# A change to a kernel

A Trainium2 kernel in raw Bass. Each change is traced through the code before it is run; then its result is given, and at the end why.

## The inputs

From the reference program:

~~~python
D_MODEL = 1024
BATCH = 1
SEQ = 256
DEPTH = 2
N_A = DEPTH // 2
N_B = DEPTH - N_A
GLA_HEADS = 4
GLA_QK = D_MODEL // 2
GLA_V = D_MODEL
GLA_HEAD_K = GLA_QK // GLA_HEADS
GLA_HEAD_V = GLA_V // GLA_HEADS
GATE_RANK = 16
GATE_TAU = 16.0
GLA_CHUNK = 64
GLA_IN = 2 * GLA_QK + 2 * GLA_V + GATE_RANK
SB_HEADS = 16
SB_HEAD_DIM = D_MODEL // SB_HEADS
BLOCK_Q = 128
D_FF = 4 * D_MODEL
DEEPNORM_ALPHA = (2.0 * DEPTH) ** 0.25
DEEPNORM_BETA = (8.0 * DEPTH) ** -0.25
LN_EPS = 1e-5
RMS_EPS = 1e-6
HEAD_DIM = 64
N_FOX_HEADS = D_MODEL // (2 * HEAD_DIM)
N_RET_HEADS = D_MODEL // (2 * HEAD_DIM)
FOX_WIDTH = N_FOX_HEADS * HEAD_DIM
RET_WIDTH = N_RET_HEADS * HEAD_DIM
MIX_WIDTH = FOX_WIDTH + RET_WIDTH
D_FF_2 = -(-8 * D_MODEL // (3 * 128)) * 128
CONV_WIDTH = 3
PLE_DIM = 256
Q_BLOCK = 128
RET_CHUNK = 128
ROPE_BASE = 10000.0
NORM_EPS = 1e-6
GN_EPS = 1e-5
IN_SIZES = (FOX_WIDTH, FOX_WIDTH, FOX_WIDTH, N_FOX_HEADS, RET_WIDTH, RET_WIDTH, RET_WIDTH, RET_WIDTH)
def setup_inputs(seed=0):
    out = dict(first_inputs(seed))
    for name, value in second_inputs(seed + 1).items():
        if name != "x":
            out[name + "_2"] = value
    return out
def setup_inputs(seed=0):
    import zlib
    import numpy as np
    out = dict(_drawn_inputs(seed))
    spreads = {}
    factors = {'gla_b_a': 4.48,
     'gla_norm_g': 8.0,
     'forget_bias_2': 25.52,
     'conv_b_2': 8.0,
     'ple_norm_w_2': 5.037}
    for name, (base, spread) in spreads.items():
        noise = np.random.default_rng([zlib.crc32(name.encode()), seed]).standard_normal(out[name].shape)
        drawn = base * np.exp(spread * noise) if base else spread * noise
        out[name] = __import__('jax').numpy.asarray(drawn.astype(out[name].dtype))
    for name, factor in factors.items():
        out[name] = (out[name] * factor).astype(out[name].dtype)
    return out
~~~

## The kernel

This version passes the check below. Parts that the changes do not touch are left out, as marked.

~~~python
import concourse.bass as bass
from concourse import mybir
from contextlib import ExitStack
import numpy as np
S = 256
D = 1024
NT = D // 128
FF = 4096
FF2 = 2816
DEPTH = 2
CW = 2048
N_UP = FF // 256
# ... lines 13 to 17 left out
GLA_H, SB_H, FOX_H, RET_H = 4, 16, 8, 8
# ... lines 19 to 27 left out
C_IN = [C_B2 + PER_B2 * n for n in range(DEPTH)]
# ... lines 29 to 33 left out
RAW, SPLIT = 6, 3
# ... lines 35 to 38 left out
PV = dict(ln_g=0, ln_b=32, b_a=64, gla_g=68, attn_w=70, ffn_w=86, ple_w=102, fin_w=118, conv_w=126,
          conv_b=126 + 6 * FT)
NPV = 126 + 8 * FT
CONST = dict(ident=0, ones=128, blk=384, tri=512, neg=640, scan=768, mask=1024, cos=1408, sin=1664, eps=1920, fold=1922)
NCONST = 1930
def build_program(nc, xT, xtok, lnp, wstream, wa1, wa2, wf, fbias, pT, params, consts, decay, out):
# ... lines 45 to 47 left out
    with ctx:
        def sb(name, shape, dt=f32):
            return ctx.enter_context(nc.sbuf_tensor(name, shape, dt))
        def sem(name):
            return ctx.enter_context(nc.semaphore(name))
        raw = sb("raw", [128, RAW, CW])
        whi = sb("whi", [128, SPLIT, CW], f32r)
        wlo = sb("wlo", [128, SPLIT, CW], f32r)
        hT = sb("hT", [128, NT, S])
        xs = sb("xs", [128, NT, 2, S], f32r)
        xhi, xlo = xs[:, :, 0, :], xs[:, :, 1, :]
# ... lines 59 to 68 left out
        pv = sb("pv", [128, NPV])
# ... lines 70 to 82 left out
        def par(name, i):
            return pv[:, PV[name] + i:PV[name] + i + 1]
# ... lines 85 to 95 left out
        yf, sqf, qf, kf, gf, hf = (flat(t) for t in (y, sq, qT, kT, gT, hT))
        wa2_sb = sqf[:, 1536:2048]
        rs = misc[:, 2048:3072]
        rs1 = misc[:, 2048:2304]
        dec = misc[:, 0:2048].rearrange("p (h s) -> p h s", h=RET_H)
        def wide(ap, n):
            return ap.unsqueeze(1).to_broadcast([ap.shape[0], n, ap.shape[1]])
        def pair(t, j):
            return t[:, 2 * j:2 * j + 2, :]
        def two(ap):
            return ap.rearrange("p (t s) -> p t s", t=2)
        acc = ctx.enter_context(nc.psum_tensor("acc", [128, NT, S], f32))
        ring = ctx.enter_context(nc.psum_tensor("ring", [128, 4, 512], f32))
        def bank(i):
            return ring[:, i, :]
        def acc_bank(i):
            return acc[:, 2 * i:2 * i + 2, :].rearrange("p t s -> p (t s)")
        def in_bank(j):
            return j if j < 4 else j % 2
        raw_in = [sem(f"raw_in{i}") for i in range(RAW)]
        hi_made, lo_made = sem("hi_made"), sem("lo_made")
        chunk_used = sem("chunk_used")
        gemm_free = sem("gemm_free")
        v_half = sem("v_half")
        const_in, wa1_in, par_in, dec_in, p_in = (sem(n) for n in ("const_in", "wa1_in", "par_in", "dec_in", "p_in"))
        x_in = [sem(f"x_in{q}") for q in range(4)]
        half_in, half_hi, half_lo = sem("half_in"), sem("half_hi"), sem("half_lo")
        zeros_made = sem("zeros_made")
        piece_in = [sem(f"piece_in{q}") for q in range(3)] + [raw_in[0]]
        piece_hi, piece_lo = sem("piece_hi"), sem("piece_lo")
        out_made, out_in = sem("out_made"), sem("out_in")
        acc_zero, acc_done, out_done = sem("acc_zero"), sem("acc_done"), sem("out_done")
        xh_made, x_made, h_made = sem("xh_made"), sem("x_made"), sem("h_made")
        y_made, mean_done, yc_made = sem("y_made"), sem("mean_done"), sem("yc_made")
        sq_made, var_done, rs_made = (sem(n) for n in ("sq_made", "var_done", "rs_made"))
        up_half, half_cross, half_sum, half_sq, half_hid = (sem("last_" + n) for n in ("up", "cross", "sum", "sq", "hi"))
        hid_cross, hid_sq, hid_hi, hid_lo = (sem(n) for n in ("hid_cross", "hid_sq", "hid_hi", "hid_lo"))
        a_cross, a_sum, g_cross, g_sum = (sem(n) for n in ("a_cross", "a_sum", "g_cross", "g_sum"))
        a_copied, conv_step, conv_made, gelu_made = (sem(n) for n in ("a_copied", "conv_step", "conv_made", "gelu_made"))
        prod_made, prod_hi, prod_lo = sem("prod_made"), sem("prod_hi"), sem("prod_lo")
        p_hi, p_lo, sig_made = sem("p_hi"), sem("p_lo"), sem("sig_made")
        wf_made, r_col_done, r_col_copied = sem("wf_made"), sem("r_col_done"), sem("r_col_copied")
        silu_made, sq_summed = sem("silu_made"), sem("sq_summed")
        z_scaled, gelu_scaled = sem("z_scaled"), sem("gelu_scaled")
        pick_made = sem("pick_made")
# ... lines 141 to 147 stand in the diff
             "a1_done", "a1_copied", "gate_done", "ln", "cum", "exp", "kend", "dec", "attd", "attc", "attm",
             "ktd", "ktc", "ud", "st", "od", "sq", "var", "rs"))
        signs_made = sem("signs_made")
        s_z, s_abs, s_ln, s_sp, s_hi, s_L, s_lw, s_w, s_wm, s_o = (sem("sb_" + n) for n in ("z", "abs", "ln", "sp", "hi", "L", "lw", "w", "wm", "o"))
        wf_in = sem("wf_in")
        f_part, f_copied = sem("fox_part"), sem("fox_copied")
        f_log, f_logit, f_ln, f_cum, f_z, f_mx, f_e, f_p, f_td, f_tc, f_o = (
            sem("fox_" + n) for n in ("log", "logit", "lnf", "cum", "z", "mx", "e", "p", "td", "tc", "o"))
        r_swap, r_rdy, r_s, r_m, r_o, r_vs, r_vc, r_sq, r_var, r_rs = (
            sem("ret_" + n) for n in ("swap", "rdy", "s", "m", "o", "vs", "vc", "sq", "var", "rs"))
        def tok(t, half):
            return slice(t * D + half * 512, t * D + half * 512 + 512)
        def ln_bank(n, t, half):
            return acc_bank(2 * t + half) if n % 2 else bank(2 * t + half)
        def turn_bank(n, t, half):
# ... lines 163 to 170 stand in the diff
            return slice(q * 512, q * 512 + 512)
        def half(i):
            return slice(i * 1024, i * 1024 + 1024)
        def gains(n):
            return kf if n == 2 else sqf
        def sb_bank(h):
            return acc_bank(2 + h % 2) if h // 2 % 2 else bank(2 + h % 2)
        class Own:
            def __init__(self, eng, s):
                self.eng, self.s, self.n = eng, s, 0
            def mark(self, ins):
                self.n += 1
                ins.then_inc(self.s, 1)
# ... lines 184 to 186 left out
            def sync(self, ins):
# ... lines 188 to 190 left out
        def _(sp):
# ... lines 192 to 197 left out
            with sp.Fori(1, N_CHUNKS // RAW) as m:
                for j in range(RAW):
                    sp.wait_ge(lo_made, m * RAW + (j + 1 - RAW))
                    sp.dma_start(raw[:, j, :], wstream[m * RAW + j]).then_inc(raw_in[j], 16)
            for c in range(N_CHUNKS // RAW * RAW, N_CHUNKS):
                sp.wait_ge(lo_made, c + 1 - RAW)
# ... lines 204 to 212 left out
        def split_hi(act, c, m=0, per=RAW):
# ... lines 214 to 216 left out
            if c >= SPLIT:
                act.wait_ge(chunk_used, m * per + (c - SPLIT + 1))
            act.copy(whi[:, c % SPLIT, :], raw[:, c % RAW, :]).then_inc(hi_made, 1)
        def split_lo(dve, c, m=0, per=RAW):
            if c >= N_CHUNKS:
                return
            dve.wait_ge(hi_made, m * per + (c + 1))
            if c >= SPLIT:
                dve.wait_ge(chunk_used, m * per + (c - SPLIT + 1))
            dve.tensor_tensor(wlo[:, c % SPLIT, :], raw[:, c % RAW, :], whi[:, c % SPLIT, :].bitcast(f32),
                              ALU.subtract).then_inc(lo_made, 1)
        @block.tensor
        def _(pe):
            def three(o, l1, l2, r1, r2, start, stop, **kw):
# ... lines 231 to 245 stand in the diff
                            mm = three(outs[t], wh[:, w], wl[:, w], xhi[:, k, :], xlo[:, k, :], k == 0 and t == 0,
                                       k == NT - 1, skip_group_check=True)
                    mm.then_inc(chunk_used, 1)
                    return
                for t in range(2):
                    if t and between is not None:
                        between()
                    for k in range(NT):
                        w = slice(k * 256 + t * 128, k * 256 + t * 128 + 128)
                        mm = three(outs[t], wh[:, w], wl[:, w], xhi[:, k, :], xlo[:, k, :], k == 0, k == NT - 1)
                mm.then_inc(chunk_used, 1)
            def rows_wide(c, b, second, ts=(0, 1), X=None, before_second_bank=None):
                wh, wl = whi[:, c % SPLIT, :], wlo[:, c % SPLIT, :]
                pe.wait_ge(lo_made, c + 1)
                for t in ts:
                    at = slice(t * 128, t * 128 + 128)
                    in_two = X is not None and t == 1 and second == 0
                    if X is not None:
                        pe.wait_ge(*((first_lo, 2) if in_two else (x_made, 4 * X + 2 * t + second + 1)))
                    if t and before_second_bank is not None:
                        pe.wait_ge(gemm_free, before_second_bank)
                    for i in range(4):
                        if in_two and i == 2:
                            pe.wait_ge(x_made, 4 * X + 3)
                        kk, w = 4 * second + i, slice(i * 512, i * 512 + 512)
                        mm = three(bank(b + t), xhi[:, kk, at], xlo[:, kk, at], wh[:, w], wl[:, w], kk == 0, kk == NT - 1,
                                   skip_group_check=True)
                    if second and t == 0:
                        mm.then_inc(v_half, 1)
                if 1 in ts:
                    mm.then_inc(chunk_used, 1)
# ... lines 277 to 298 left out
            def wide_gemm(c, b, x_need=None, mc=0, between=None, by_halves=False):
                pe.wait_ge(lo_made, mc + (c + 1))
                wh, wl = whi[:, c % SPLIT, :], wlo[:, c % SPLIT, :]
                order = ([(k, t) for k in range(NT) for t in range(2)] if x_need is not None else
                         [(k, t) for t in range(2) for k in range(NT)])
                for k, t in order:
                    if x_need is not None and k % 2 == 0 and t == 0:
                        pe.wait_ge(x_made, 4 * x_need + k // 2 + 1)
# ... lines 307 to 309 left out
                    pe.matmul(bank(b + t)[:, 0:256], wl[:, w], xhi[:, k, :], start=k == 0, stop=False,
                              skip_group_check=True)
# ... lines 312 to 315 left out
                mm.then_inc(chunk_used, 1)
            def wide_half(c, X, t):
                at = slice(t * 128, t * 128 + 128)
                if t == 0:
                    pe.wait_ge(lo_made, c + 1)
                wh, wl = whi[:, c % SPLIT, :], wlo[:, c % SPLIT, :]
                for k in range(NT):
                    if t == 1 and k == 0:
                        pe.wait_ge(first_lo, {2: 1, 5: 3}[X])
                    elif k % 4 == (2 if t == 1 and k < 4 else 0):
                        pe.wait_ge(x_made, 4 * X + 2 * t + k // 4 + 1)
                    for f in range(2):
                        w, o = slice(k * 256 + f * 128, k * 256 + f * 128 + 128), two(bank(f))
                        pe.matmul(o[:, 0, at], wl[:, w], xhi[:, k, at], start=t == 0 and k == 0, stop=False,
                                  skip_group_check=True)
                        mm = pe.matmul(o[:, :, at], wh[:, w], xs[:, k, :, at], start=False, stop=k == NT - 1,
# ... lines 332 to 337 stand in the diff
                    w = slice(k * D + half * 512, k * D + half * 512 + 512)
                    at = slice(t * 128, t * 128 + 128)
                    pe.matmul(o, l1[:, k, at], wh[:, w], start=first and k == 0, stop=False, skip_group_check=True)
                    pe.matmul(o, l1[:, k, at], wl[:, w], start=False, stop=False, skip_group_check=True)
                    mm = pe.matmul(o, l2[:, k, at], wh[:, w], start=False, stop=last and k == 1, skip_group_check=True)
                return mm
            def busy(o, n):
                for _ in range(n):
                    pe.matmul(o, ident, cosT, start=True, stop=True, skip_group_check=True)
            def turn(n, t, src):
                for half in range(2):
                    in_two = n < 3 and t == 1 and half == 0
                    pe.wait_ge(*((first_h, n + 1) if in_two else (ln_h, 4 * n + 2 * t + half + 1)))
                    for f in range(4):
                        if in_two and f == 2:
                            mm.then_inc(first_T, 1)
                            pe.wait_ge(ln_h, 4 * n + 2 * t + half + 1)
                        at = t * D + half * 512 + f * 128
                        to = acc_bank(1) if in_two and f >= 2 else turn_bank(n, t, half)
                        mm = pe.transpose(to[:, f * 128:f * 128 + 128], src[:, at:at + 128], ident)
                    mm.then_inc(ln_T, 1)
            def last_two(n, a, b, src, early):
# ... lines 360 to 362 left out
                yield
                for half in range(2):
                    rows_half(n, cb, 0, half, *xb, False, True).then_inc(ln_acc, 1)
                for half in range(2):
                    mm = rows_half(n, ca, 1, half, *xa, False, False)
                mm.then_inc(chunk_used, 1)
                rows_half(n, cb, 1, 0, *xb, False, True).then_inc(ln_acc, 1)
# ... lines 370 to 382 stand in the diff
                pe.wait_ge(lo_made, c0 + 3)
                pe.wait_ge(x_made, 4 * X + 3)
                end = last_two(n, (c0 + 2, *x_of(2)), (c0 + 3, *x_of(3)), hf, early)
                next(end)
                pe.wait_ge(lo_made, c0 + 4)
                pe.wait_ge(x_made, 4 * X + 4)
                for _ in end:
                    pass
            def rows_product(n, c0, X, before_second, early):
                for j in range(2):
                    pe.wait_ge(lo_made, c0 + j + 1)
                    pe.wait_ge(x_made, 4 * X + j + 1)
                    for t in range(2):
                        if j == 0 and t == 1:
                            before_second()
                        for half in range(2):
                            mm = rows_half(n, c0 + j, t, half, xhi[:, 2 * j:2 * j + 2, :], xlo[:, 2 * j:2 * j + 2, :],
                                           j == 0, False)
                    mm.then_inc(chunk_used, 1)
                rows_end(n, c0, X, early)
            def down(c, s, mc=0, last=False):
                pe.wait_ge(lo_made, mc + (c + 1))
# ... lines 405 to 412 left out
                mm.then_inc(chunk_used, 1)
# ... lines 414 to 464 left out
            def mlp(n, x_need, last_src, early):
                c0, free, h0, m1 = C_MLP[n], FREE[f"mlp{n}"], N_UP * n, 2 * n + 1
                def hid(i):
                    return hhi[:, i % 3, :, :], hlo[:, i % 3, :, :]
                def step(i, m=0):
                    cu = c0 + 2 * i - 1
                    if i > 1:
                        pe.wait_ge(gemm_free, m * 6 + (free + i - 1))
                    wide_gemm(cu, 2 * (i % 2), mc=m * 12, by_halves=i == N_UP - 1)
                    if i == N_UP - 1:
                        return
                    pe.wait_ge(hid_lo, m * 6 + (h0 + i))
                    pe.wait_ge(lo_made, m * 12 + (cu + 2))
                    for t in range(2):
                        for half in range(2):
                            mm = rows_half(m1, cu + 1, t, half, *hid(i - 1), i == 1, False)
                    mm.then_inc(chunk_used, 1)
                wide_half(c0, x_need, 1)
                for i in range(1, 3):
                    step(i)
                with pe.Fori(0, (N_UP - 4) // 6) as m:
                    for i in range(3, 9):
                        step(i, m)
                step(N_UP - 1)
                pe.wait_ge(hid_lo, h0 + N_UP - 1)
                pe.wait_ge(lo_made, c0 + 2 * N_UP - 1)
                end = last_two(m1, (c0 + 2 * N_UP - 2, *hid(N_UP - 2)), (c0 + 2 * N_UP - 1, *hid(N_UP - 1)), last_src, early)
                next(end)
                pe.wait_ge(hid_lo, h0 + N_UP)
                pe.wait_ge(lo_made, c0 + 2 * N_UP)
                for _ in end:
                    pass
# ... lines 497 to 549 left out
            def turned_keys():
# ... lines 551 to 556 left out
                for t in range(2):
                    tok = slice(t * 128, t * 128 + 128)
# ... lines 559 to 583 left out
            def output(h):
                for e in range(2):
                    ec = h * 256 + e * 128
                    for t in range(2):
                        pe.matmul(acc[:, 2 * h + e, t * 128:t * 128 + 128], v[:, t, ec:ec + 128],
                                  attm[:, t, h * 128:h * 128 + 128], start=True, stop=False, skip_group_check=True)
                        for n in (2 * t, 2 * t + 1):
                            if n:
                                sc = (n - 1) * 1024 + ec
                                mm = pe.matmul(acc[:, 2 * h + e, n * 64:n * 64 + 64], misc[:, sc:sc + 128],
                                               qT[:, h, n * 64:n * 64 + 64], start=False, stop=True,
                                               skip_group_check=True)
# ... lines 596 to 633 left out
            def sb_sums(h):
                b = sb_bank(h)
                high, low = (sp_part(t, h) for t in (hhi, hlo))
# ... lines 637 to 642 left out
                pe.matmul(b[:, 128:256], neg_r, low[:, 256:384], start=False, stop=True,
                          skip_group_check=True).then_inc(s_lw, 1)
# ... lines 645 to 659 left out
            def out_rows(j, t):
                if t == 0:
                    pe.wait_ge(lo_made, C_SB_O + j + 1)
                    pe.wait_ge(x_made, 4 * 4 + j + 1)
                for half in range(2):
                    mm = rows_half(2, C_SB_O + j, t, half, xhi[:, 2 * j:2 * j + 2, :], xlo[:, 2 * j:2 * j + 2, :], j == 0, False)
                if t:
                    mm.then_inc(chunk_used, 1)
# ... lines 668 to 675 left out
            sb_sums(13)
            sb_values(5)
            pe.wait_ge(s_w, 14)
            out_rows(0, 1)
            sb_values(6)
            sb_sums(14)
            sb_sums(15)
# ... lines 683 to 689 stand in the diff
                    if L == 0:
                        pe.wait_ge(wf_made, 1)
                    pe.wait_ge(y_made, 4 * 3 * L + 4)
                    by_fours(wf_sb[:, L, :, :]).then_inc(f_part, 1)
                def forget_fold():
                    pe.wait_ge(f_copied, L + 1)
                    pe.matmul(acc[0:FOX_H, 1, :], fold, a1_sb, start=True, stop=True,
                              skip_group_check=True).then_inc(f_log, 1)
                def scale_column():
                    pe.wait_ge(rs_made, 3 * L + 1)
                    for t in range(2):
                        mm = pe.matmul(acc[:, 4, t:t + 1], rs1[:, t * 128:t * 128 + 128], ident[:, 0:1],
                                       start=(t == 0), stop=True, skip_group_check=True)
                    mm.then_inc(r_col_done, 1)
                def fox_scores(p):
# ... lines 705 to 710 left out
                    for part in range(4):
                        for h in (2 * p, 2 * p + 1):
                            b, r = bank(2 + h % 2), slice(64 * (h % 2), 64 * (h % 2) + 40)
                            q, k = qT[head(h), p, :], kT[head(h), p, :]
                            if part == 0:
                                pe.matmul(b[:, 0:128], q[:, 0:128], k[:, 0:128], start=True, stop=False,
                                          skip_group_check=True)
                            elif part == 1:
                                pe.matmul(b[:, 128:384], q[:, 128:256], k, start=False, stop=False,
                                          skip_group_check=True)
                            elif part == 2:
                                pe.matmul(b[:, 0:128], pick[r, h, :], cum_hl[r, 0:128], start=False, stop=False,
                                          skip_group_check=True)
                            else:
                                pe.matmul(b[:, 128:384], pick[r, h, :], cum_hl[r, :], start=False, stop=True,
                                          skip_group_check=True).then_inc(f_z, 1)
                def fox_turn(p):
                    for h in (2 * p, 2 * p + 1):
                        b, P = bank(2 + h % 2), sqf[:, (h % 2) * 384:(h % 2) * 384 + 384]
# ... lines 730 to 734 left out
                    if p == 0:
                        pe.wait_ge(gemm_free, FREE[f"in{L}"] + 6)
                    pe.wait_ge(f_tc, FOX_H * L + 2 * p + 2)
                    value_pair(p, p * 128, sqf[:, 768:1152], sqf[:, 1152:1536]).then_inc(f_o, 2)
                for j in range(14):
                    if j >= 4:
                        if j not in (5, 11):
# ... lines 742 to 749 stand in the diff
                        squares_sum(3 * L, acc[:, 7, :])
                        forget_fold()
                    if j == 3:
                        scale_column()
                    if j >= 6 and j % 2 == 0:
                        fox_values((j - 6) // 2)
                    if 4 <= j < 12:
# ... lines 757 to 797 left out
        def _(act):
# ... lines 799 to 801 left out
            def x_high(X, src, waits):
                for j in range(4):
                    act.wait_ge(*waits(j))
                    act.copy(pair(xhi, j), src(j)).then_inc(xh_made, 1)
            def from_h(X):
                return lambda j: (h_made, H_OF[X] + j + 1)
            def squares(n, src, made, base, last=False):
                for j in range(4):
                    act.wait_ge(made, base + j + 1)
                    if last and j == 3:
# ... lines 812 to 815 left out
            def power(r, psum, scale, eps):
                own.sync(act.activation(r, psum, ACT.Ln, bias=eps_col[eps], scale=scale))
                return act.activation(r, r, ACT.Exp, scale=-0.5)
            def inverse_root(n, psum, eps):
                act.wait_ge(var_done, n + 1)
                power(rs1, psum, 1 / D, eps).then_inc(rs_made, 1)
            def layer_norm(n, X, last=False):
                def scale(t):
                    act.wait_ge(ln_mean, 2 * n + t + 1)
                    st = ln_st[:, t, :]
                    own.sync(act.activation(gf[:, 0:1024], yf[:, t * D:t * D + D], ACT.Square, bias=st[:, 2:3],
# ... lines 827 to 843 stand in the diff
                    if part == 0:
                        act.wait_ge(raw_in[c % RAW], 16 * (c // RAW + 1))
                        act.wait_ge(chunk_used, c - SPLIT + 1)
                    cols = slice(part * 1024, part * 1024 + 1024)
                    ins = act.copy(whi[:, c % SPLIT, cols], raw[:, c % RAW, cols])
                    if part:
# ... lines 850 to 865 stand in the diff
            def load_gb(n):
                act.dma_start(gains(n), lnp[n]).then_inc(gb_in, 16)
            def weighted_high(n, w, i0, j):
                act.wait_ge(y_made, 4 * n + j + 1)
                for t in (2 * j, 2 * j + 1):
                    ins = act.activation(xhi[:, t, :], hT[:, t, :], ACT.Copy, scale=par(w, i0 + t))
                ins.then_inc(xh_made, 1)
            def squares_of_h(n, last=False):
                squares(n, hT, y_made, 4 * n, last)
            def evacuate(c, n, dest, between, first_row, rows_done):
                for j in range(n):
                    split_hi(act, c + j + AHEAD)
                    row = j - first_row
                    if row in (1, 3):
                        b = j % 4 - 1
                        act.wait_ge(v_half, rows_done + row // 2 + 1)
                        act.copy(v_rows(0, row // 2), bank(b)).then_inc(gemm_free, 1)
                        act.wait_ge(chunk_used, c + j + 1)
                        act.copy(v_rows(1, row // 2), bank(b + 1)).then_inc(gemm_free, 1)
                    elif row not in (0, 2):
                        act.wait_ge(chunk_used, c + j + 1)
                        d, func, scale = dest(j)
                        act.activation(d, two(bank(j % 4)), func, scale=scale).then_inc(gemm_free, 1)
# ... lines 889 to 895 left out
            def mlp(n):
                c0, free, h0 = C_MLP[n], FREE[f"mlp{n}"], N_UP * n
                def crossed(c, i, m=0):
                    act.wait_ge(chunk_used, m * 12 + (c + 1))
                    act.copy(pair(qT, i % 3), cross_half(2 * (i % 2))).then_inc(hid_cross, 1)
                def high(i, m=0):
                    s = i % 3
                    act.wait_ge(hid_sq, m * 6 + (h0 + i + 1))
                    act.copy(hhi[:, s, :, :], pair(qT, s)).then_inc(hid_hi, 1)
                def step(i, m=0):
                    cu = c0 + 2 * i - 1
                    split_hi(act, cu + AHEAD, m, 12)
                    crossed(cu, i, m)
                    high(i, m)
                    split_hi(act, cu + 1 + AHEAD, m, 12)
                split_hi(act, c0 + AHEAD)
                crossed(c0, 0)
                high(0)
                for i in range(1, 3):
                    step(i)
                with act.Fori(0, (N_UP - 4) // 6) as m:
                    for i in range(3, 9):
                        step(i, m)
                i, cu = N_UP - 1, c0 + 2 * N_UP - 3
                s = i % 3
                split_hi(act, cu + AHEAD)
                def last_crossed(t):
                    act.wait_ge(*((chunk_used, cu + 1) if t else (up_half, n + 1)))
                    act.copy(qT[:, 2 * s + t, :], cross_half(2 * (i % 2))[:, t, :]).then_inc(hid_cross if t else half_cross, 1)
                def last_high(t):
                    act.wait_ge(*((hid_sq, h0 + i + 1) if t else (half_sq, n + 1)))
                    act.copy(hhi[:, s, t, :], qT[:, 2 * s + t, :]).then_inc(hid_hi if t else half_hid, 1)
                last_crossed(0)
                last_high(0)
                last_crossed(1)
                last_high(1)
                split_hi(act, cu + 1 + AHEAD)
            def ffn(L):
# ... lines 934 to 945 left out
                def high(i, m=0):
                    s = i % 2
                    act.wait_ge(prod_made, m * 2 + (b + i + 1))
                    act.copy(hhi[:, s, :, :], two(gf[:, s * 512:s * 512 + 512])).then_inc(prod_hi, 1)
# ... lines 950 to 1100 left out
            for L in range(DEPTH):
                X = 6 + 4 * L
# ... lines 1103 to 1208 left out
        def _(dve):
            own = Own(dve, dve_own)
            def x_low(X, src, js=range(4)):
                for j in js:
                    dve.wait_ge(xh_made, 4 * X + j + 1)
                    dve.tensor_tensor(pair(xlo, j), src(j), pair(xhi, j).bitcast(f32), ALU.subtract).then_inc(x_made, 1)
# ... lines 1215 to 1217 left out
            def layer_norm(n, X, last=False):
                dest = yf if last else hf
                def residual(t, half):
                    if t and half:
                        dve.wait_ge(chunk_used, (C_GLA_O + 4, C_MLP[0] + 2 * N_UP, C_SB_O + 4, C_MLP[1] + 2 * N_UP)[n])
                    else:
                        dve.wait_ge(ln_acc, 3 * n + 2 * t + half + 1)
# ... lines 1225 to 1227 left out
                def centre(t):
                    st = ln_st[:, t, :]
                    dve.tensor_scalar(st[:, 2:3], st[:, 0:1], st[:, 1:2], -1 / D, ALU.add, ALU.mult).then_inc(ln_mean, 1)
                    dve.wait_ge(ln_mean, 2 * n + t + 1)
                    return [own.mark(dve.scalar_tensor_tensor(hf[:, tok(t, half)], yf[:, tok(t, half)], st[:, 2:3],
                                                              gains(n)[:, half * 512:half * 512 + 512], ALU.add, ALU.mult))
                            for half in range(2)]
                def normed(t, half, centred):
                    own.need(centred)
                    if half == 0:
                        dve.wait_ge(ln_rs, 2 * n + t + 1)
                    at = half * 512
                    if not last and t == 1 and half == 0:
                        dve.scalar_tensor_tensor(dest[:, D:D + 256], hf[:, D:D + 256], ln_st[:, 1, 4:5],
                                                 gains(n)[:, D:D + 256], ALU.mult, ALU.add).then_inc(first_h, 1)
                        at = 256
                    to = slice(t * D + at, t * D + half * 512 + 512)
# ... lines 1245 to 1259 stand in the diff
                                              x_part(xhi, 1, 0)[:, 0:2, :].bitcast(f32), ALU.subtract).then_inc(first_lo, 1)
                        k = slice(2 if in_two else 0, 4)
                        dve.wait_ge(xh_made, 4 * X + 2 * t + half + 1)
                        dve.tensor_tensor(x_part(xlo, t, half)[:, k, :], b[:, k, :],
                                          x_part(xhi, t, half)[:, k, :].bitcast(f32), ALU.subtract).then_inc(x_made, 1)
                if n == 0:
                    dve.wait_ge(xt_in, 16)
                dve.wait_ge(gb_in, 16 * (n + 1))
                residual(0, 0)
                own.need(residual(0, 1))
                c = centre(0)
# ... lines 1271 to 1294 stand in the diff
                    for t in (2 * j, 2 * j + 1):
                        ins = dve.scalar_tensor_tensor(xlo[:, t, :], hT[:, t, :], par(w, i0 + t),
                                                       xhi[:, t, :].bitcast(f32), ALU.mult, ALU.subtract)
                    ins.then_inc(x_made, 1)
            def sum_squares(n):
                dve.wait_ge(sq_made, 4 * n + 4)
                own.sync(dve.tensor_tensor(sq[:, 0:4, :], sq[:, 0:4, :], sq[:, 4:8, :], ALU.add))
                own.sync(dve.tensor_tensor(sq[:, 0:2, :], sq[:, 0:2, :], sq[:, 2:4, :], ALU.add))
                dve.tensor_tensor(sq[:, 0, :], sq[:, 0, :], sq[:, 1, :], ALU.add).then_inc(sq_summed, 1)
            def final_norm():
                for t in range(NT):
                    dve.wait_ge(y_made, 4 * 6 + t // 2 + 1)
                    n = own.mark(dve.tensor_scalar(kT[:, t, :], hT[:, t, :], par("fin_w", t), None, ALU.mult))
                own.need(n)
                dve.wait_ge(rs_made, 6 + 1)
                for j in range(4):
                    dve.tensor_tensor(pair(y, j), pair(kT, j), wide(rs1, 2), ALU.mult).then_inc(out_made, 1)
            def mlp(n):
                c0, free, h0 = C_MLP[n], FREE[f"mlp{n}"], N_UP * n
                def hidden(i, m=0):
# ... lines 1315 to 1322 left out
                    dve.tensor_tensor(hlo[:, s, :, :], pair(qT, s), hhi[:, s, :, :].bitcast(f32),
                                      ALU.subtract).then_inc(hid_lo, 1)
# ... lines 1325 to 1347 left out
                def last_low(t):
                    dve.wait_ge(*((hid_sq, h0 + i + 1) if t else (half_sq, n + 1)))
                    dve.wait_ge(*((hid_hi, h0 + i + 1) if t else (half_hid, n + 1)))
                    ins = dve.tensor_tensor(hlo[:, s, t, :], qT[:, 2 * s + t, :], hhi[:, s, t, :].bitcast(f32),
# ... lines 1352 to 1371 left out
            def ffn(L):
# ... lines 1373 to 1375 left out
                def a_part(c, i, m=0):
                    s = i % 2
                    at, half = yf[:, 1024:1536], yf[:, 0:512]
# ... lines 1379 to 1383 left out
                def conv(i, m=0):
                    s = i % 2
                    dve.wait_ge(a_copied, m * 2 + (b + i + 1))
                    for step in range(3):
                        for t in range(2):
                            o = kf[:, s * 512 + t * 256:s * 512 + t * 256 + 256]
                            at = s * 516 + t * 258 + 2 - step
                            tile = m * 4 + (2 * i + t)
                            w = pv[:, bass.ds(tile + (PV["conv_w"] + (3 * L + 2 - step) * FT), 1)]
                            if step == 0:
                                bias = pv[:, bass.ds(tile + (PV["conv_b"] + L * FT), 1)]
                                ins = dve.tensor_scalar(o, qf[:, at:at + 256], w, bias, ALU.mult, ALU.add)
                            else:
                                ins = dve.scalar_tensor_tensor(o, qf[:, at:at + 256], w, o, ALU.mult, ALU.add)
# ... lines 1398 to 1414 left out
                def low(i, m=0):
                    s = i % 2
                    dve.wait_ge(prod_made, m * 2 + (b + i + 1))
                    dve.wait_ge(prod_hi, m * 2 + (b + i + 1))
                    dve.tensor_tensor(hlo[:, s, :, :], two(gf[:, s * 512:s * 512 + 512]), hhi[:, s, :, :].bitcast(f32),
                                      ALU.subtract).then_inc(prod_lo, 1)
# ... lines 1421 to 1467 left out
            for h in range(GLA_H):
                s = slice(h * 256, h * 256 + 256)
                last = dve.tensor_tensor_scan(b4[:, s], scanm, yf[:, s], 0.0, ALU.mult, ALU.add)
# ... lines 1471 to 1487 left out
            for L in range(DEPTH):
                w = pv[:, PV["attn_w"] + 8 * L:PV["attn_w"] + 8 * L + 8].unsqueeze(2).to_broadcast([128, NT, 32])
                ins = dve.tensor_tensor(wf_sb[:, L, :, :], wf_sb[:, L, :, :], w, ALU.mult)
# ... lines 1491 to 1493 left out
            for n in range(3):
                dve.wait_ge(g_ud, max(n + 1, 2))
                for h in range(GLA_H):
                    u = acc_bank(2 * (n % 2) + h // 2)[:, (h % 2) * 256:(h % 2) * 256 + 256]
                    at = n * 1024 + h * 256
                    if n == 0:
                        ins = dve.tensor_copy(misc[:, at:at + 256], u)
                    else:
                        d = sqf[:, h * 256 + n * 64 + 63:h * 256 + n * 64 + 64]
                        ins = dve.scalar_tensor_tensor(misc[:, at:at + 256], misc[:, at - 1024:at - 768], d, u,
# ... lines 1504 to 1510 left out
            for h in range(GLA_H):
                dve.wait_ge(g_rs, h + 1)
                own.sync(dve.tensor_tensor(pair(y, h), pair(acc, h), wide(rs[:, h * 256:h * 256 + 256], 2), ALU.mult))
                for e in range(2):
                    t = 2 * h + e
                    ins = dve.scalar_tensor_tensor(y[:, t, :], y[:, t, :], par("gla_g", e), gT[:, t, :],
# ... lines 1517 to 1577 left out
            mlp(1)
            layer_norm(3, 6, last=True)
# ... lines 1580 to 1582 left out
            for L in range(DEPTH):
                X = 6 + 4 * L
                sum_squares(3 * L)
                split_lo(dve, C_IN[L] + AHEAD)
                dve.wait_ge(f_part, L + 1)
                dve.tensor_copy(a1_sb, acc[:, 0, :]).then_inc(f_copied, 1)
                split_lo(dve, C_IN[L] + 1 + AHEAD)
                dve.wait_ge(rs_made, 3 * L + 1)
                dve.wait_ge(f_log, L + 1)
                dve.tensor_tensor(cum[:, 1, :], acc[0:FOX_H, 1, :], rs1[0:FOX_H, :], ALU.mult).then_inc(f_logit, 1)
                def scaled(j, dest, scale=1.0):
# ... lines 1594 to 1600 stand in the diff
                own.sync(dve.tensor_scalar(cum[:, 1, :], cum[:, 1, :], fb_sb[:, L:L + 1], 0.0, ALU.add, ALU.min))
                own.sync(dve.tensor_tensor(cum[:, 1, :], cum[:, 1, :], cum[:, 0, :], ALU.subtract))
                own.sync(dve.tensor_tensor_scan(cum[:, 2, :], cst[0:FOX_H, CONST["ones"]:CONST["ones"] + S], cum[:, 1, :],
                                                0.0, ALU.mult, ALU.add))
                dve.wait_ge(pick_made, L + 1)
                for a in (0, 64):
                    n = own.mark(dve.tensor_scalar(cum_hl[a:a + FOX_H, :], cum[:, 2, :], -1.0, None, ALU.mult))
                own.need(n)
                for a in (0, 64):
                    ins = dve.scalar_tensor_tensor(cum_hl[a + 32:a + 32 + FOX_H, :], cum[:, 2, :], -1.0,
                                                   cum_hl[0:FOX_H, :].bitcast(f32), ALU.mult, ALU.subtract)
                ins.then_inc(f_cum, 1)
                scaled(1, pair(qT, 1), 0.125)
                for j in (2, 3):
                    split_lo(dve, C_IN[L] + j + AHEAD)
                    scaled(j, pair(kT, j - 2))
                split_lo(dve, C_IN[L] + 4 + AHEAD)
                def centre_values():
# ... lines 1619 to 1622 left out
                    for t in range(2):
                        ins = dve.scalar_tensor_tensor(by_head[:, t], v_sum[:, t, :].unsqueeze(2).to_broadcast([128, RET_H, 64]),
                                                       -1 / 64, by_head[:, t], ALU.mult, ALU.add)
                    ins.then_inc(r_vc, 1)
                def rotary(n):
                    t, turned = (kT if n else qT)[:, 4:8, :], gT[:, 0:4, :]
# ... lines 1629 to 1778 left out
    def mlp(n):
        up, down = _cols(i["mlp_w_up"][n]), _rows(i["mlp_w_down"][n])
        parts.append(up[0:1])
        for s in range(1, N_UP):
            parts.extend([up[s:s + 1], down[s - 1:s]])
        parts.append(down[N_UP - 1:])
# ... lines 1785 to 1792 left out
        parts.extend((_wide_cols if p is fv or p is rv else _cols)(p) for p in (fq, fk, fv, rq, rk, rv, rg))
# ... lines 1794 to 1856 left out
~~~

## The check

Each version is built for the chip and then run in the instruction-level simulator with its race detector on. The run must end, and the outputs must be finite and agree with the reference within bounds. A version can fail by a data race, a semaphore race, a deadlock, NaN or inf, wrong values, a read of memory that it has not written, or a refusal by the build. The simulator fills memory that was never written with NaN and refuses most reads of bytes that still belong to an earlier tile.

## Change 1, to the kernel above

~~~diff
--- before.py
+++ after.py
@@ -141,7 +141,7 @@
         proj_done = sem("proj_done")
         xt_in, gb_in = sem("xt_in"), sem("gb_in")
         first_h, first_T, first_hi, first_lo = (sem("first_" + n) for n in ("h", "T", "hi", "lo"))
-        ln_acc, ln_mean, ln_rs, ln_h, ln_T, ln_w = (sem("ln_" + n) for n in ("acc", "mean", "rs", "h", "T", "w"))
+        ln_acc, ln_mean, ln_rs, ln_h, ln_T = (sem("ln_" + n) for n in ("acc", "mean", "rs", "h", "T"))
         dve_own, act_own, pool_own = sem("dve_own"), sem("act_own"), sem("pool_own")
         (a1_done, a1_copied, gate_done, g_ln, g_cum, g_exp, g_kend, g_dec, g_attd, g_attc, g_attm, g_ktd, g_ktc,
          g_ud, g_st, g_od, g_sq, g_var, g_rs) = (sem("gla_" + n) for n in (
@@ -163,8 +163,6 @@
             return bank(2 * t + half) if n % 2 else acc_bank(2 * t + half)
         def four(ap):
             return ap.rearrange("p (f s) -> p f s", f=4)
-        def h_weighted(t, half):
-            return four(kf[:, tok(t, half)])
         def x_part(x, t, half):
             return x[:, 4 * half:4 * half + 4, t * 128:t * 128 + 128]
         def piece(q):
@@ -231,15 +229,13 @@
                 pe.matmul(o, l1, r1, start=start, stop=False, **kw)
                 pe.matmul(o, l1, r2, start=False, stop=False, **kw)
                 return pe.matmul(o, l2, r1, start=False, stop=stop, **kw)
-            def gemm(c, b, x_need=None, m=0, turned=False, between=None):
+            def gemm(c, b, x_need=None, m=0, between=None):
                 pe.wait_ge(lo_made, m * RAW + (c + 1))
                 wh, wl = whi[:, c % SPLIT, :], wlo[:, c % SPLIT, :]
                 outs = [bank(b)[:, t * 256:t * 256 + 256] for t in range(2)]
                 if x_need is not None:
                     for k in range(NT):
-                        if turned and k % 4 == 0:
-                            pe.wait_ge(x_made, 4 * x_need + k // 2 + 2)
-                        if not turned and k % 2 == 0:
+                        if k % 2 == 0:
                             pe.wait_ge(x_made, 4 * x_need + k // 2 + 1)
                         for t in range(2):
                             w = slice(k * 256 + t * 128, k * 256 + t * 128 + 128)
@@ -332,6 +328,20 @@
                                        skip_group_check=True)
                 if t == 1:
                     mm.then_inc(chunk_used, 1)
+            def gemm_half(c, X, t):
+                at = slice(t * 128, t * 128 + 128)
+                if t == 0:
+                    pe.wait_ge(lo_made, c + 1)
+                wh, wl = whi[:, c % SPLIT, :], wlo[:, c % SPLIT, :]
+                for k in range(NT):
+                    if k % 4 == 0:
+                        pe.wait_ge(x_made, 4 * X + 2 * t + k // 4 + 1)
+                    for f in range(2):
+                        w = slice(k * 256 + f * 128, k * 256 + f * 128 + 128)
+                        mm = three(two(acc_bank(1))[:, f, at], wh[:, w], wl[:, w], xhi[:, k, at], xlo[:, k, at],
+                                   t == 0 and k == 0 and f == 0, k == NT - 1, skip_group_check=True)
+                if t == 1:
+                    mm.then_inc(chunk_used, 1)
             def rows_half(n, c, t, half, l1, l2, first, last, ks=range(2)):
                 o, wh, wl = ln_bank(n, t, half), whi[:, c % SPLIT, :], wlo[:, c % SPLIT, :]
                 for k in range(2):
@@ -370,13 +380,8 @@
                 turn(n, 0, src)
                 rows_half(n, cb, 1, 1, *xb, False, True).then_inc(chunk_used, 1)
                 yield
-                if early is not None:
-                    early()
-                else:
-                    busy(ln_bank(n, 0, 0)[:, 0:256], 7)
+                early()
                 turn(n, 1, src)
-                if early is None:
-                    busy(ln_bank(n, 0, 0)[:, 0:256], 3)
             def rows_end(n, c0, X, early):
                 def x_of(j):
                     return xhi[:, 2 * j:2 * j + 2, :], xlo[:, 2 * j:2 * j + 2, :]
@@ -683,7 +688,7 @@
             out_rows(1, 1)
             sb_values(7)
             rows_end(2, C_SB_O, 4, lambda: wide_half(C_MLP[1], 5, 0))
-            mlp(1, 5, yf, None)
+            mlp(1, 5, yf, lambda: gemm_half(C_IN[0], 6, 0))
             for L in range(DEPTH):
                 X = 6 + 4 * L
                 def forget_logits():
@@ -742,8 +747,10 @@
                             pe.wait_ge(gemm_free, FREE[f"in{L}"] + (j - 3 if j < 6 else j - 1))
                     if j in (4, 5, 10, 11):
                         rows_wide(C_IN[L] + j, 0, j % 2, (0, 1), None, FREE[f"in{L}"] + {4: 2, 10: 10}[j] if j % 2 == 0 else None)
+                    elif L == 0 and j == 0:
+                        gemm_half(C_IN[0], 6, 1)
                     else:
-                        gemm(C_IN[L] + j, in_bank(j), X if j == 0 else None, turned=L == 0)
+                        gemm(C_IN[L] + j, in_bank(j), X if j == 0 else None)
                     if j == 0:
                         forget_logits()
                     if j == 1:
@@ -827,17 +834,24 @@
                                             accum_out=st[:, 3:4]))
                     own.sync(act.activation(st[:, 4:5], st[:, 3:4], ACT.Ln, bias=eps_col[LN_EPS], scale=1 / D))
                     act.activation(st[:, 4:5], st[:, 4:5], ACT.Exp, scale=-0.5).then_inc(ln_rs, 1)
+                def high_weighted(t, half):
+                    act.wait_ge(ln_T, 4 * n + 2 * t + half + 1)
+                    b = four(turn_bank(n, t, half))
+                    for f in range(4):
+                        ins = act.activation(x_part(xhi, t, half)[:, f, :], b[:, f, :], ACT.Copy,
+                                             scale=par("attn_w", 4 * half + f))
+                    ins.then_inc(xh_made, 1)
                 def high(t, half):
-                    in_two = not last and t == 1 and half == 0
+                    in_two = t == 1 and half == 0
                     if in_two:
                         act.wait_ge(first_T, n + 1)
                         act.copy(x_part(xhi, 1, 0)[:, 0:2, :], four(turn_bank(n, 1, 0))[:, 0:2, :]).then_inc(first_hi, 1)
-                    act.wait_ge(ln_w if last else ln_T, (0 if last else 4 * n) + 2 * t + half + 1)
-                    b = h_weighted(t, half) if last else four(acc_bank(1) if in_two else turn_bank(n, t, half))
+                    act.wait_ge(ln_T, 4 * n + 2 * t + half + 1)
+                    b = four(acc_bank(1) if in_two else turn_bank(n, t, half))
                     k = slice(2 if in_two else 0, 4)
                     act.copy(x_part(xhi, t, half)[:, k, :], b[:, k, :]).then_inc(xh_made, 1)
                 def keep(t, half):
-                    act.wait_ge(ln_T, 4 * n + 2 * t + half + 1)
+                    act.wait_ge(x_made, 4 * X + 2 * t + half + 1)
                     return act.copy(x_part(hT, t, half), four(turn_bank(n, t, half)))
                 def ahead_high(part):
                     c = (C_GLA_O + 3, C_MLP[0] + 2 * N_UP - 1, C_SB_O + 3, C_MLP[1] + 2 * N_UP - 1)[n] + AHEAD
@@ -850,16 +864,17 @@
                         ins.then_inc(hi_made, 1)
                 scale(0)
                 ahead_high(0)
-                high(0, 0)
-                high(0, 1)
+                (high_weighted if last else high)(0, 0)
+                (high_weighted if last else high)(0, 1)
                 ahead_high(1)
                 scale(1)
                 if last:
-                    act.wait_ge(ln_h, 4 * n + 4)
+                    act.wait_ge(ln_h, 4 * n + 2)
                     keep(0, 0)
                 for half in range(2):
-                    high(1, half)
+                    (high_weighted if last else high)(1, half)
                 if last:
+                    act.wait_ge(ln_h, 4 * n + 4)
                     keep(0, 1)
                     keep(1, 0).then_inc(y_made, 2)
                     keep(1, 1).then_inc(y_made, 2)
@@ -1245,15 +1260,18 @@
                     dve.scalar_tensor_tensor(dest[:, to], hf[:, to], ln_st[:, t, 4:5],
                                              gains(n)[:, D + at:D + half * 512 + 512], ALU.mult,
                                              ALU.add).then_inc(ln_h, 1)
-                def weighted(t, half):
-                    w = pv[:, PV["attn_w"] + 4 * half:PV["attn_w"] + 4 * half + 4]
-                    dve.wait_ge(ln_T, 4 * n + 2 * t + half + 1)
-                    dve.tensor_tensor(h_weighted(t, half), four(turn_bank(n, t, half)),
-                                      w.unsqueeze(2).to_broadcast([128, 4, 128]), ALU.mult).then_inc(ln_w, 1)
-                def low(t, halves=range(2)):
-                    for half in halves:
-                        in_two = not last and t == 1 and half == 0
-                        b = h_weighted(t, half) if last else four(acc_bank(1) if in_two else turn_bank(n, t, half))
+                def low_weighted(t):
+                    for half in range(2):
+                        dve.wait_ge(xh_made, 4 * X + 2 * t + half + 1)
+                        b = four(turn_bank(n, t, half))
+                        for f in range(4):
+                            ins = dve.scalar_tensor_tensor(x_part(xlo, t, half)[:, f, :], b[:, f, :], par("attn_w", 4 * half + f),
+                                                           x_part(xhi, t, half)[:, f, :].bitcast(f32), ALU.mult, ALU.subtract)
+                        ins.then_inc(x_made, 1)
+                def low(t):
+                    for half in range(2):
+                        in_two = t == 1 and half == 0
+                        b = four(acc_bank(1) if in_two else turn_bank(n, t, half))
                         if in_two:
                             dve.wait_ge(first_hi, n + 1)
                             dve.tensor_tensor(x_part(xlo, 1, 0)[:, 0:2, :], four(turn_bank(n, 1, 0))[:, 0:2, :],
@@ -1271,24 +1289,12 @@
                 normed(0, 0, c[0])
                 normed(0, 1, c[1])
                 residual(1, 0)
-                if last:
-                    weighted(0, 0)
-                    weighted(0, 1)
-                else:
-                    low(0)
+                (low_weighted if last else low)(0)
                 own.need(residual(1, 1))
                 c = centre(1)
                 normed(1, 0, c[0])
                 normed(1, 1, c[1])
-                if not last:
-                    low(1)
-                    return
-                weighted(1, 0)
-                low(0, [0])
-                weighted(1, 1)
-                low(1, [0])
-                low(0, [1])
-                low(1, [1])
+                (low_weighted if last else low)(1)
             def weighted_low(X, w, i0, js=range(4)):
                 for j in js:
                     dve.wait_ge(xh_made, 4 * X + j + 1)
@@ -1594,7 +1600,7 @@
                     dve.wait_ge(chunk_used, C_IN[L] + j + 1)
                     if j in (6, 12):
                         dve.wait_ge(gemm_free, FREE[f"in{L}"] + j)
-                    dve.scalar_tensor_tensor(dest, two(bank(in_bank(j))), scale, wide(rs1, 2), ALU.mult,
+                    dve.scalar_tensor_tensor(dest, two(acc_bank(1) if L + j == 0 else bank(in_bank(j))), scale, wide(rs1, 2), ALU.mult,
                                              ALU.mult).then_inc(gemm_free, 1)
                 scaled(0, pair(qT, 0), 0.125)
                 dve.wait_ge(f_ln, L + 1)
~~~

### Trace

1. Hunks in order.
 - `ln_w` and `h_weighted` (a view of `kf`) go.
 - `gemm` loses `turned`.
 - `gemm_half(c, X, t)` is new and writes `acc_bank(1)`.
 - `last_two` calls `early()` always; both `busy` calls go.
 - `mlp(1, ...)` passes `gemm_half(C_IN[0], 6, 0)` as `early`.
 - At L=0, j=0 PE runs `gemm_half(C_IN[0], 6, 1)`.
 - ACT gains `high_weighted`; `keep` waits on `x_made` instead of `ln_T`; `keep(0, 0)` waits for `ln_h` 4n+2, and the 4n+4 wait moves before `keep(0, 1)`.
 - DVE gains `low_weighted` in place of `weighted` plus the reordered `low` calls.
 - `scaled` reads `acc_bank(1)` when `L + j == 0`.

2. PSUM map for n=3. `ln_bank(3,t,half)` is `acc_bank(2t+half)`, `turn_bank(3,t,half)` is `bank(2t+half)`. `acc_bank(1)` therefore holds the residual product of t=0, half=1. Can the early `gemm_half` overwrite it before DVE reads it? DVE does `own.need(residual(0, 1))`, then `centre(0)`, `normed(0, ...)` with `ln_h` 13 and 14. PE's `turn(3, 0)` waits for those before `early()` is reached. The read is complete by then. `residual(1, 0)` and `residual(1, 1)` read acc banks 2 and 3, so neither shares a bank with the new writes.

3. Flags in `gemm_half`. Start is true only at t=0, k=0, f=0. The Trainium skill's PSUM page says a start clears the bits of the whole 2 KiB bank in the written quadrants, without clearing data. Columns are f*256 + t*128: t=0 fills 0:128 and 256:384, t=1 fills 128:256 and 384:512. The f=1, k=0 product finds clear bits and overwrites; its next products add. Between the halves PE runs only `turn(3, 1)`, into `bank(2)` and `bank(3)`; its split target `acc_bank(1)` requires `n < 3`. No other start strikes acc bank 1, so t=1 also overwrites first and then adds. One bank holds 512 fp32, exactly filled.

4. `gemm_half` waits. t=0 needs `x_made` 25 at k=0 and 26 at k=4; t=1 needs 27 and 28. `low_weighted(0)` increments to 25 (t=0, half 0) and 26; `low_weighted(1)` to 27 and 28. Half 0 is k 0..3, half 1 is k 4..7: each value covers what is read. The old order (0,0),(1,0),(0,1),(1,1) had needed `turned`; with both removed, the ordinary 4X+2t+half+1 numbering fits.

5. Deadlock around the early call. PE: `turn(3,0)`, last `rows_half` with `chunk_used`, then `early()`. It needs `x_made` 26, thus `xh_made` 26, thus ACT `high_weighted(0,1)` on `ln_T` 14, already issued by `turn(3,0)`. Before `low_weighted(0)` DVE needs `residual(1,0)`, fed by `ln_acc` increment 3, issued by PE before the yield. Then `residual(1,1)` waits for `chunk_used` C_MLP[1]+2*N_UP, incremented before `early()`. ACT `scale(1)` needs `centre(1)`, which follows. `keep(0,0)` needs `x_made` 25, earlier than `centre(1)` on DVE. `high_weighted(1,0)` needs `ln_T` 15, after early; `normed(1, ...)` needs only `ln_rs`. No ring.

6. `lo_made >= C_IN[0]+1` in early: is that split available without PE advancing? ACT's mlp tail issues `split_hi(act, cu + 1 + AHEAD)` before the norm, and `ahead_high` covers the next chunk. The DVE counterpart and AHEAD are in lines left out. The printed n=2 call `wide_half(C_MLP[1], 5, 0)` also demands the following chunk's `lo_made` at this point, and DVE's loop begins at `C_IN[L] + AHEAD`, so earlier chunks are split before it. Nothing printed puts C_IN[0] behind early.
 `chunk_used` rises once for this chunk, at t=1; the slot stays protected between halves.

7. hT hazard: `hf = flat(hT)`. `keep(0,0)` writes `hT[:, 0:4, 0:128]`, flat columns within 0:1024. `normed(0, ...)` reads `hf` 0:1024, ending at `ln_h` 14; `residual(1, ...)` and `centre(1)` work in token columns 1024:2048. So is 4n+2 = 14 enough? Yes for half 0. `keep(0,1)` writes within 1024:2048, where `normed(1, ...)` reads until `ln_h` 16; the moved `act.wait_ge(ln_h, 4 * n + 4)` stands just before it. PE's transposes read `yf` (last), not `hf`.

8. Bank conflicts ACT against DVE. ACT reads `bank(0)` after `ln_T` 13, DVE after `xh_made` 25, then `keep(0,0)` after `x_made` 25. The same chain holds for banks 1, 2, 3 at 26, 27, 28. While DVE is in bank 0, ACT is in bank 1; while DVE is in bank 1, `keep(0,0)` is in bank 0. PE transposes to bank 3 while ACT may be in bank 2: separate. The changed `keep` wait is what separates its read from DVE's.

9. Next PE writers. j=0 no longer touches `bank(0)`. j=1 writes `bank(1)`, which `keep(0,1)` may still read. Between them `forget_logits()` at j=0 does `pe.wait_ge(y_made, 4 * 3 * L + 4)` = 4, reached only by `keep(1,1)`'s increment; earlier keeps precede it on ACT's strict FIFO, and `keep(1,0)` carries the first +2. The increment of the last keep follows the other reads on the same engine. Banks 1 to 3 are free.

10. `scaled(0)` at L=0 waits for `chunk_used` C_IN[0]+1, attached to the final t=1 matmul; matmuls complete in order by the Trainium skill's TensorE page. `two(acc_bank(1))` is [128,2,256], with f as output tile, matching weight columns k*256+f*128. Does any matmul enter acc bank 1 before that read? `forget_logits` is copied from `acc[:, 0, :]` and `forget_fold` uses `acc[0:FOX_H, 1, :]`: bank 0. `scale_column` uses acc tile 4 (bank 2), `squares_sum` tile 7 (bank 3). `fox_values(0)` waits for `gemm_free` FREE+6, past this read. `by_fours` has its body left out. L=1 gives L+j=1 and keeps `bank(0)`.

11. Operands. ACT Copy takes a [128,1] `par` scale from PSUM input to SBUF, as `weighted_high` does from SBUF. `scalar_tensor_tensor` has one PSUM tensor (`b`) and one SBUF tensor (`xhi`), same start partition; the two-PSUM restriction is not met. Low = h*w - xhi, the right remainder. Gain index 4*half+f is the tile of L=0. The half of `xs` written for t=1 is disjoint from that read by the early t=0 product.

12. Unconditional `early()`: could another caller pass None? The call of `mlp(0, ...)` is left out; the printed calls pass lambdas, and `rows_wide` has a `ts` argument and the `first_lo` 2 case suited to an early half after norm 1. No printed line contradicts it. `busy` carried no semaphore.

13. Weighing: no fault is found. The riskiest access is the early write to `acc_bank(1)`, closed by `own.need(residual(0, 1))` and PE's `ln_h` wait; next is `keep(0,0)` over `hf`, closed by `ln_h` 14. The forecast is a pass, with left-out callers as remaining doubt.

Verdict before the run: it passes the check (chance of passing: 87 in 100).

### Result

The version passed the check.

## Why change 1 passed

A near version failed with a data race:

~~~text
RaceCondition: Single-core race (core 0)
WRITE(hT) without proper synchronization with prior op WRITE(hT) which is DVE instruction #385, but this WRITE is only synchronized with DVE instructions through #384.
Prior Instruction I-8748 : DVE TensorScalarPtr wait:S[ln_mean]>=8 out=[dt.float32@hT_set+1024:[[2048, 128], [1, 512]]] in=[dt.float32@y_set+1024:[[2048, 128], [1, 512]], dt.float32@ln_st_set+7:[[10, 128], [1, 1]], dt.float32@sq_set:[[2048, 128], [1, 512]]] op0=AluOpType.add reverse0=False op1=AluOpType.mult reverse1=False apply_transpose=False is_tensor_scalar_addr=False is_scalar_tensor_tensor=True is_tensor_tensor_scan=False negate_second_output=False  update:S[dve_own]++1
[cut]
~~~

From that version to this one:

~~~diff
--- before.py
+++ after.py
@@ -872,8 +872,9 @@
                     act.wait_ge(ln_h, 4 * n + 2)
                     keep(0, 0)
-                    keep(0, 1)
                 for half in range(2):
                     (high_weighted if last else high)(1, half)
                 if last:
+                    act.wait_ge(ln_h, 4 * n + 4)
+                    keep(0, 1)
                     keep(1, 0).then_inc(y_made, 2)
                     keep(1, 1).then_inc(y_made, 2)
~~~

`hf` is `flat(hT)`, so DVE's centred values and the kept transposes share bytes. `keep(0, 1)` writes `hT[:, 4:8, 0:128]`, which lies in flat columns 1024:2048. `centre(1)` writes `hf[:, tok(1, half)]` over those same columns, and `normed(1, ...)` reads them until `ln_h` reaches 4·3+4 = 16.

In the near version both keeps stood under `act.wait_ge(ln_h, 4 * n + 2)`, which is 14 and covers only `normed(0, ...)`. The message names a DVE write at `hT_set+1024`, 512 columns, waiting for `ln_mean` 8 = 2·3+1+1. That is the first centred write of `centre(1)`. ACT was ordered only through the DVE instruction before it, likely the one that raised `ln_mean` to 8, for which `scale(1)` waits. The message does not name the ACT write; it is likely `keep(0, 1)`.

Here `act.wait_ge(ln_h, 4 * n + 4)` stands directly before `keep(0, 1)`, after both centred writes and both halves of `normed(1, ...)`. `keep(0, 0)` stays at 14 safely, since it touches only columns inside 0:1024, last used by `normed(0, 1)`.

The deciding rule, that a write must be ordered after another engine's accesses to the same bytes, comes from the message; the overlap comes from the code.

On a chip. No chip run of this version is shown, and a pass in the simulator leaves that open.

The trace in hindsight. The forecast was right. Step 7 decided it: it placed `keep(0,1)` inside 1024:2048, found the wait for 16 directly before it, and found 14 enough for `keep(0,0)`. Two statements are false. Step 8 says that while DVE is in bank 1, `keep(0,0)` is in bank 0; but `keep(0,0)` stands behind `scale(1)` on ACT, which waits for `ln_mean` 8, and DVE raises that in `centre(1)`, after both halves of `low_weighted(0)`. The two are therefore ordered, and no bank conflict follows. Step 5 says "`normed(1, ...)` needs only `ln_rs`"; it also does `own.need(centred)`. That need is met by DVE's own earlier centred writes, so the absence of a ring stands. Step 6 rested on left-out lines for AHEAD and the DVE split, step 10 on the hidden body of `by_fours`, and step 12 partly on a guess about `mlp(0, ...)`. The pass settles these doubts for the simulator: the early call did not hang, and no caller broke it by passing None. Step 13 ranks the `acc_bank(1)` write above the `hT` overlap, yet the near run broke at the overlap.

To carry over. When a copy into a buffer that aliases another engine's scratch is moved earlier, work out its flat columns and check that the wait covers the last access to those columns, not merely the last access of the same token half.
